# A change to a kernel

A Trainium2 kernel in Tile. Each change is traced through the code before it is run; then its result is given, and at the end why.

## The inputs

From the reference program:

~~~python
D_MODEL = 1024
BATCH = 1
SEQ = 1024
DEPTH = 1
CHUNK = 64
MIX_W = D_MODEL
FOX_W = MIX_W // 2
LRU_W = MIX_W - FOX_W
FOX_HEADS = 8
FOX_HD = FOX_W // FOX_HEADS
LRU_BLOCKS = 8
LRU_BW = LRU_W // LRU_BLOCKS
LRU_C = 8.0
CONV_K = 4
D_FF = 4 * D_MODEL
Q_BLOCK = 128
LN_EPS = 1e-5
DN_ALPHA = (2.0 * DEPTH) ** 0.25
DN_BETA = (8.0 * DEPTH) ** -0.25
Q_OFF = 0
K_OFF = Q_OFF + FOX_W
V_OFF = K_OFF + FOX_W
LX_OFF = V_OFF + FOX_W
LG_OFF = LX_OFF + LRU_W
FG_OFF = LG_OFF + LRU_W
IN_COLS = FG_OFF + FOX_HEADS
kernel_name = "fox_rglru_macaron_deepnorm_block"
_drawn_inputs = setup_inputs
def setup_inputs(seed: int = 0) -> dict:
    key = jax.random.key(seed)
    ks = iter(jax.random.split(key, 32))
    f32 = jnp.float32
    def nrm(shape, scale):
        return jax.random.normal(next(ks), shape, f32) * scale
    d_in, d_ff = D_MODEL ** -0.5, D_FF ** -0.5
    x = jax.random.normal(next(ks), (BATCH, SEQ, D_MODEL), f32)
    w_in = nrm((DEPTH, D_MODEL, IN_COLS), d_in)
    w_in = w_in.at[:, :, V_OFF:V_OFF + FOX_W].multiply(DN_BETA)
    a0 = jax.random.uniform(next(ks), (DEPTH, LRU_W), f32, 0.9, 0.999)
    p = a0 ** (1.0 / LRU_C)
    lru_lambda = jnp.log(p) - jnp.log1p(-p)
    return {
        "x": x,
        "ffn1_w_gate": nrm((DEPTH, D_MODEL, D_FF), d_in),
        "ffn1_w_up": nrm((DEPTH, D_MODEL, D_FF), d_in),
        "ffn1_w_down": nrm((DEPTH, D_FF, D_MODEL), d_ff * DN_BETA),
        "ln1_g": 1.0 + nrm((DEPTH, D_MODEL), 0.02),
        "ln1_b": nrm((DEPTH, D_MODEL), 0.02),
        "w_in": w_in,
        "b_forget": 3.0 + nrm((DEPTH, FOX_HEADS), 0.1),
        "conv_w": nrm((DEPTH, CONV_K, LRU_W), CONV_K ** -0.5),
        "conv_b": nrm((DEPTH, LRU_W), 0.02),
        "rg_wa": nrm((DEPTH, LRU_BLOCKS, LRU_BW, LRU_BW), LRU_BW ** -0.5),
        "rg_ba": nrm((DEPTH, LRU_BLOCKS, LRU_BW), 0.02),
        "rg_wx": nrm((DEPTH, LRU_BLOCKS, LRU_BW, LRU_BW), LRU_BW ** -0.5),
        "rg_bx": nrm((DEPTH, LRU_BLOCKS, LRU_BW), 0.02),
        "lru_lambda": lru_lambda,
        "w_out": nrm((DEPTH, MIX_W, D_MODEL), (MIX_W ** -0.5) * DN_BETA),
        "ln2_g": 1.0 + nrm((DEPTH, D_MODEL), 0.02),
        "ln2_b": nrm((DEPTH, D_MODEL), 0.02),
        "ffn2_w_gate": nrm((DEPTH, D_MODEL, D_FF), d_in),
        "ffn2_w_up": nrm((DEPTH, D_MODEL, D_FF), d_in),
        "ffn2_w_down": nrm((DEPTH, D_FF, D_MODEL), d_ff * DN_BETA),
        "ln3_g": 1.0 + nrm((DEPTH, D_MODEL), 0.02),
        "ln3_b": nrm((DEPTH, D_MODEL), 0.02),
    }
def setup_inputs(seed=0):
    import zlib
    import numpy as np
    out = dict(_drawn_inputs(seed))
    spreads = {}
    factors = {'ln1_g': 2.671,
     'b_forget': 64.0,
     'rg_ba': 30.05,
     'rg_bx': 28.697,
     'ln2_g': 2.831,
     'ln2_b': 2.847,
     'ln3_g': 7.538,
     'ln3_b': 7.769}
    for name, (base, spread) in spreads.items():
        noise = np.random.default_rng([zlib.crc32(name.encode()), seed]).standard_normal(out[name].shape)
        drawn = base * np.exp(spread * noise) if base else spread * noise
        out[name] = __import__('jax').numpy.asarray(drawn.astype(out[name].dtype))
    for name, factor in factors.items():
        out[name] = (out[name] * factor).astype(out[name].dtype)
    return out
~~~

## The kernel

This version passes the check below. Parts that the changes do not touch are left out, as marked.

~~~python
import math
from contextlib import ExitStack, contextmanager, nullcontext
import concourse.bass as bass
import concourse.tile as tile
from concourse import mybir
from concourse._compat import with_exitstack
from concourse.masks import make_identity
F32 = mybir.dt.float32
F32R = mybir.dt.float32r
I32 = mybir.dt.int32
AF = mybir.ActivationFunctionType
ALU = mybir.AluOpType
PSUM = bass.MemoryType.PSUM
DRAM = bass.MemoryType.DRAM
P = 128
D = 1024
T = 1024
FF = 4096
KT = D // P
NT = T // P
H = 512
FOX = 512
HEADS = 8
Q_OFF, K_OFF, V_OFF, LX_OFF, LG_OFF, FG_OFF = 0, 512, 1024, 1536, 2048, 2560
ALPHA = 2.0 ** 0.25
EPS = 1e-5
VW = 256 + 2 * HEADS
PRODUCTS = {
# ... lines 29 to 36 left out
GELU_C = math.sqrt(2.0 / math.pi)
LINE = 64
ENGINES = {mybir.EngineType.PE, mybir.EngineType.DVE, mybir.EngineType.Activation}
EDGE = 56
def f32(ap):
    return ap.bitcast(F32)
class Block:
    def __init__(self, ctx, tc):
# ... lines 45 to 47 left out
        def pool(name, bufs=1, **kw):
            return ctx.enter_context(tc.tile_pool(name=name, bufs=bufs, **kw))
        self.edge = pool("edge", side="right")
        self.edge.tile([P, EDGE], F32, name="edge")
        self.const = pool("const")
        self.rawp = pool("rawp", 2)
# ... lines 54 to 57 left out
        self.ident = self.const.tile([P, P], F32, name="ident")
        make_identity(nc, self.ident)
        self.eps = self.const.tile([P, 1], F32, name="eps")
        nc.vector.memset(self.eps, EPS)
    @contextmanager
    def pool(self, name, bufs=1, **kw):
        with self.tc.tile_pool(name=self.nm(name), bufs=bufs, reuse_waits="tile", **kw) as p:
            yield p
    @contextmanager
    def banks(self):
        with self.pool("bank", 6, space=PSUM) as ps, self.pool("sum", 2, space=PSUM) as xs:
            self.sum_bank = lambda: xs.tile([P, H], F32, tag="x", name=self.nm("x"))
            yield lambda: ps.tile([P, H], F32, tag="b", name=self.nm("b"))
    def issue_behind(self, later, earlier):
        self.tc.add_manual_dep(later.ins, earlier.ins.name, mybir.DependencyInfo(mybir.DependencyClass.NoSync, mybir.DependencyReason.DATA),
                               reason="issue_behind")
    def fetch(self, dst, src):
        if self.fetched is None:
            self.fetched = self.nc.sync.dma_start(dst, src)
        else:
            with self.tc.issue_after(self.fetched.ins):
                self.fetched = self.nc.sync.dma_start(dst, src)
    def row(self):
        return self.rowp.tile([P, D], F32, tag="row", name=self.nm("row"))
    def open_acc(self, src, half):
        if half == 0:
            self.acc = [self.row() for _ in range(NT)]
        for i in range(4 * half, 4 * half + 4):
            self.fetch(self.acc[i], src[i * P:(i + 1) * P, :])
            self.scale_acc(i)
    def scale_acc(self, i):
        self.nc.scalar.activation(self.acc[i], self.acc[i], AF.Copy, scale=ALPHA)
    @contextmanager
    def psum(self):
        with self.pool("psS", 2, space=PSUM) as self.psS, self.pool("psA", 4, space=PSUM) as self.psA:
            yield
    def nm(self, s):
        self.n += 1
        return f"{s}_{self.n}"
    def s_tile(self):
        return self.psS.tile([P, 2, H], F32, tag="s", name=self.nm("s"))
    def s_banks(self):
        s = self.s_tile()
        return iter([s[:, 0, :], s[:, 1, :]]).__next__
    def a_tile(self):
        return self.psA.tile([P, H], F32, tag="a", name=self.nm("a"))
    def raw(self, shape):
        return self.rawp.tile(shape, F32, tag="raw", name=self.nm("raw"))
    def split(self, src, shape, pool, tag):
        nc = self.nc
        hi = pool.tile(shape, F32R, tag=tag, name=self.nm("hi"))
        lo = pool.tile(shape, F32R, tag=tag, name=self.nm("lo"))
        nc.scalar.copy(hi, src)
        nc.vector.tensor_tensor(lo, src, f32(hi), ALU.subtract)
        return hi, lo
    def split_ws(self, src, k):
        hi, lo = (self.wsp.tile([P, 4 * VW], F32R, tag="ws", name=self.nm("w"))[:, 0:D].rearrange("p (k c) -> p k c", k=k) for _ in range(2))
        self.nc.scalar.copy(hi, src)
        self.nc.vector.tensor_tensor(lo, src, f32(hi), ALU.subtract)
        return hi, lo
    def mm3(self, out, lhs, rhs, first, last, goes_on=False):
        mm = self.nc.tensor.matmul
        (ah, al), (bh, bl) = lhs, rhs
        mm(out, ah, bh, start=first, stop=False, skip_group_check=goes_on)
        mm(out, ah, bl, start=False, stop=False, skip_group_check=goes_on)
        mm(out, al, bh, start=False, stop=last, skip_group_check=goes_on)
    def open_xT(self, pool, half):
        self.xT[half] = [[pool.tile([P, 4, H], F32R, tag=f"w{2 * n + l}", name=self.nm("xT")) for l in range(2)] for n in range(2)]
    def x_parts(self, half, k):
        return tuple(t[:, k % 4, :] for t in self.xT[half][k // 4])
    def to_xT(self, i, in_s):
        nc = self.nc
        cols = slice((i % 4) * P, (i % 4 + 1) * P)
        bank = self.s_banks() if in_s else self.a_tile
        for half in range(2):
            xh, xl = (t[:, :, cols] for t in self.xT[i // 4][half])
            pt = self.transposed(self.acc[i], half, bank)
            nc.scalar.copy(xh, pt)
            self.mark = nc.vector.tensor_tensor(xl, pt, f32(xh), ALU.subtract)
        self.scale_acc(i)
    def load_gb(self, g, b, gb):
        for t, v in zip(gb, (g, b)):
            self.fetch(t, bass.AP(tensor=v.tensor, offset=v.offset, ap=[[0, P], [1, D]]))
        self.nc.gpsimd.tensor_scalar(gb[0], gb[0], -1.0, 1.0, op0=ALU.mult, op1=ALU.mult)
        self.gb = gb
    def layer_norm(self, i, done=None):
        nc, v, gb = self.nc, self.nc.vector, self.gb
        a = self.acc[i]
        st = self.small.tile([P, 2, 6], F32, tag="st", name=self.nm("st"))
        for j in range(2):
            v.bn_stats(st[:, j, :], a[:, j * H:(j + 1) * H])
        s = self.small.tile([P, 8], F32, tag="ln", name=self.nm("ln"))
        mv, sd, y, w = s[:, 0:2], s[:, 2:3], s[:, 3:4], s[:, 4:5]
        v.bn_aggr(mv, st)
        v.scalar_tensor_tensor(a, a, mv[:, 0:1], gb[0], op0=ALU.subtract, op1=ALU.mult)
        nc.scalar.activation(sd, mv[:, 1:2], AF.Sqrt, bias=self.eps)
        v.tensor_scalar(w, mv[:, 1:2], EPS, 0.5, op0=ALU.add, op1=ALU.mult)
        v.reciprocal(y, sd)
        v.scalar_tensor_tensor(w, y, w, y, op0=ALU.mult, op1=ALU.mult)
        v.scalar_tensor_tensor(y, w, 1.5, y, op0=ALU.subtract, op1=ALU.mult)
        for ds in (slice(0, H), slice(H, D)) if done else (slice(0, D),):
            v.scalar_tensor_tensor(a[:, ds], a[:, ds], y, gb[1][:, ds], op0=ALU.mult, op1=ALU.add)
            if done:
                done(i, ds)
    def project(self, out, w, half, wsl=slice(0, P)):
        for k in range(KT):
            self.mm3(out, (w[0][:, k, wsl], w[1][:, k, wsl]), self.x_parts(half, k), k == 0, k == KT - 1)
    def down_tile(self, i, f_tiles, scale, halves=(0, 1)):
        ts = slice(i * P, (i + 1) * P)
        for d in halves:
            ds = slice(d * H, (d + 1) * H)
            pa = self.a_tile()
            for n, (h, w) in enumerate(f_tiles):
                self.mm3(pa, tuple(v[:, ts] for v in h), tuple(v[:, ds] for v in w), n == 0, n == len(f_tiles) - 1)
            self.nc.vector.scalar_tensor_tensor(self.acc[i][:, ds], pa, scale, self.acc[i][:, ds], op0=ALU.mult, op1=ALU.add)
    def open_blocks(self, pool, names):
        for n in names:
            t = tuple(pool.tile([P, KT if n == "1" else 4, H], F32R, name=self.nm("A" + n)) for _ in range(2))
            if n == "1":
                self.A["11"] = tuple(v[:, 0:4, :] for v in t)
                self.A["12"] = tuple(v[:, 4:KT, :] for v in t)
            else:
                self.A[n] = t
    def transposed(self, rows, half, bank):
        pt = bank()
        for k in range(4):
            c = (4 * half + k) * P
            self.nc.tensor.transpose(pt[:, k * P:(k + 1) * P], rows[:, c:c + P], self.ident)
        return pt.rearrange("p (k t) -> p k t", t=P)
    def block_parts(self, name, j, src):
        hi, lo = (t[:, :, j * P:(j + 1) * P] for t in self.A[name])
        self.nc.scalar.copy(hi, src)
        self.nc.vector.tensor_tensor(lo, src, f32(hi), ALU.subtract)
    def block_1(self, j, half, rows, bank):
        self.block_parts(("11", "12")[half], j, self.transposed(rows, half, bank))
    def gu_views(self, *ws):
        return [w.rearrange("(k p) f -> p k f", p=P) for w in ws]
    def first_raws(self, *ws):
        raws = [self.raw([P, KT, 2 * P]) for _ in ws]
        def load(half):
            ks = slice(4 * half, 4 * half + 4)
            for r, w in zip(raws, self.gu_views(*ws)):
                self.nc.sync.dma_start(r[:, ks, :], w[:, ks, 0:2 * P])
        return raws, load
    def gate_up(self, wg, wu, h_d, rows, bank, tp, wsp, raws, later=None, aside=None, js=(0, 1, 2, 3)):
        nc, v = self.nc, self.nc.vector
        A = self.A
        def block(dt=F32):
            return wsp.tile([P, 4, P], dt, tag="ws", name=self.nm("ws"))
        def two_blocks():
            return block(F32R), block(F32R)
        def parts(src, to=None):
            hi, lo = to or two_blocks()
            nc.scalar.copy(hi, src)
            v.tensor_tensor(lo, src, f32(hi), ALU.subtract)
            return hi, lo
        def less(x, y):
            t = tp.tile([P, 4, P], F32, tag="t", name=self.nm("t"))
            v.tensor_tensor(t, x, y, ALU.subtract)
            return t
        def quarters(r):
            return r[:, 0:4, 0:P], r[:, 0:4, P:], r[:, 4:KT, 0:P], r[:, 4:KT, P:]
        def weights(pair, view, w):
            r = self.raw([P, KT, 2 * P])
            nc.sync.dma_start(r, view[:, :, pair * 2 * P:(pair + 1) * 2 * P])
            b11, b12, b21, b22 = quarters(r)
            w["11"] = parts(b11)
            w["21"] = parts(b21)
            t1 = less(b12, b11)
            t2 = less(b22, t1)
            w["t2"] = parts(t2)
            w["t1"] = parts(t1)
            w["t3"] = parts(less(b22, b12))
            w["22"] = parts(b22)
            w["t4"] = parts(less(b21, t2))
        def first_pair(g, u):
            both = g, u
            q = {m: quarters(r) for m, r in zip(both, raws)}
            r1, r2 = rows[0:4], rows[4:NT]
            late = []
            def put(to, src):
                hi, lo = to
                nc.scalar.copy(hi, src)
                late.append((lo, src, hi))
            def do(n=1):
                for _ in range(n):
                    lo, src, hi = late.pop(0)
                    v.tensor_tensor(lo, src, f32(hi), ALU.subtract)
            def place(name, j):
                return tuple(x[:, :, j * P:(j + 1) * P] for x in A[name])
            def fill(m, n, src):
                m.w[n] = homes[n, m] if (n, m) in homes else two_blocks()
                put(m.w[n], src)
            homes = {(n, m): two_blocks() for n in ("11", "21", "t1") for m in both}
            t21 = [block() for _ in range(4)]
            t1, t2, t4, t3 = {}, {}, {}, {}
            if later:
                for j in range(4):
                    put(place("11", j), self.transposed(r1[j], 0, bank))
                    do()
                put(place("12", 0), self.transposed(r1[0], 1, bank))
                fill(g, "11", q[g][0])
                do()
                for j in (1, 2):
                    put(place("12", j), self.transposed(r1[j], 1, bank))
                    do()
                fill(u, "11", q[u][0])
                do()
                put(place("12", 3), self.transposed(r1[3], 1, bank))
                do(2)
            else:
                for m in both:
                    fill(m, "11", q[m][0])
                do(2)
            g.sum, u.sum = self.sum_bank(), self.sum_bank()
            g.product("11", "11", g.sum, True)
            t1[g] = less(q[g][1], q[g][0])
            fill(g, "21", q[g][2])
            t1[u] = less(q[u][1], q[u][0])
            do()
            fill(u, "21", q[u][2])
            u.product("11", "11", u.sum, True)
            s = [block() for _ in range(4)]
            fill(g, "t1", t1[g])
            do()
            if later:
                nc.scalar.copy(g.s1, g.sum)
            fill(u, "t1", t1[u])
            do()
            t2[g] = less(q[g][3], t1[g])
            do()
            t2[u] = less(q[u][3], t1[u])
            a22, two = {}, {}
            def add_two(m):
                v.tensor_tensor(m.c[0], two[m], m.s1, ALU.add)
            def put_22(*js):
                for j in js:
                    put(place("22", j), a22[j])
            for n, j in enumerate(js):
                nc.scalar.copy(t21[j], self.transposed(r2[j], 0, bank))
                a22[j] = self.transposed(r2[j], 1, bank)
                if n == (0 if later else 1):
                    nc.scalar.copy(u.s1, u.sum)
                if n:
                    put(place("s1", js[n - 1]), s[js[n - 1]])
                elif not later:
                    nc.scalar.copy(g.s1, g.sum)
                v.tensor_tensor(s[j], a22[j], t21[j], ALU.add)
                if n:
                    do()
            put(place("s1", js[3]), s[js[3]])
            two[g] = g.product("21", "12")
            put_22(js[0])
            do(2)
            two[u] = u.product("21", "12")
            add_two(g)
            if later:
                later()
            put_22(*js[1:])
            g.z = g.product("t1", "s1")
            do(3)
            a11 = [self.transposed(r1[j], 0, bank) for j in range(2)]
            u.z = u.product("t1", "s1")
            add_two(u)
            a11 += [self.transposed(r1[j], 0, bank) for j in (2, 3)]
            for m in both:
                t4[m] = less(q[m][2], t2[m])
            fill(g, "t4", t4[g])
            fill(u, "t4", t4[u])
            do(2)
            nc.scalar.copy(g.s5, g.z)
            four = {g: g.product("t4", "22")}
            def s2(j):
                v.tensor_tensor(s[j], s[j], a11[j], ALU.subtract)
                put(place("s2", j), s[j])
            def s3(j):
                v.tensor_tensor(t21[j], a11[j], t21[j], ALU.subtract)
                put(place("s3", j), t21[j])
            s2(0)
            s3(0)
            s2(1)
            do(2)
            four[u] = u.product("t4", "22")
            nc.scalar.copy(u.s5, u.z)
            s2(2)
            do()
            s2(3)
            do()
            fill(g, "t2", t2[g])
            do()
            fill(u, "t2", t2[u])
            do()
            nc.scalar.copy(g.c[2], four[g])
            g.product("t2", "s2", g.sum)
            s3(1)
            do()
            u.product("t2", "s2", u.sum)
            nc.scalar.copy(u.c[2], four[u])
            s3(2)
            do()
            s3(3)
            do()
            for m in both:
                t3[m] = less(q[m][3], q[m][1])
            a12 = [self.transposed(r1[j], 1, bank) for j in range(4)]
            fill(g, "t3", t3[g])
            do()
            fill(u, "t3", t3[u])
            do()
            fill(g, "22", q[g][3])
            do()
            fill(u, "22", q[u][3])
            do(2)
            def s4(j):
                v.tensor_tensor(s[j], a12[j], s[j], ALU.subtract)
                put(place("s4", j), s[j])
            def add_seven(m):
                v.tensor_tensor(m.c[3], m.sum, m.s5, ALU.add)
                v.tensor_tensor(m.c[2], m.c[2], m.sum, ALU.add)
            nc.scalar.copy(g.u, g.sum)
            s4(0)
            nc.scalar.copy(u.u, u.sum)
            g.product("t3", "s3", g.sum)
            s4(1)
            do()
            for m in both:
                v.tensor_tensor(m.u, m.u, m.s5, ALU.add)
            s4(2)
            do()
            u.product("t3", "s3", u.sum)
            s4(3)
            do()
            add_seven(g)
            do()
            three = {m: m.product("22", "s4") for m in both}
            add_seven(u)
            for m in both:
                v.tensor_tensor(m.c[1], three[m], m.u, ALU.add)
        class Matrix:
            def __init__(m, rows, s1, u, s5):
                m.w, m.s1, m.u, m.s5 = {}, s1, u, s5
                m.c = [r[:, k * H:(k + 1) * H] for k in range(2) for r in rows]
            def product(m, n, a, x=None, new=False):
                if x is None:
                    x, new = bank(), True
                for k in range(4):
                    self.mm3(x, tuple(t[:, k, :] for t in m.w[n]), tuple(t[:, k, :] for t in A[a]), new and k == 0, k == 3, not new)
                return x
            def one(m):
                m.sum = self.sum_bank()
                m.product("11", "11", m.sum, True)
                nc.scalar.copy(m.s1, m.sum)
            def two(m):
                v.tensor_tensor(m.c[0], m.product("21", "12"), m.s1, ALU.add)
            def six(m):
                nc.scalar.copy(m.u, m.product("t2", "s2", m.sum))
            def five(m):
                m.z = m.product("t1", "s1")
                nc.scalar.copy(m.s5, m.z)
            def seven(m):
                v.tensor_tensor(m.c[3], m.product("t3", "s3", m.sum), m.s5, ALU.add)
            def three(m):
                v.tensor_tensor(m.c[1], m.product("22", "s4", m.z), m.u, ALU.add)
            def four(m):
                self.last_copy = nc.scalar.copy(m.c[2], m.product("t4", "22", m.sum))
        def silu(g):
            for t in g:
                nc.scalar.activation(t, t, AF.Silu)
        def halves(r):
            return r[:, 0:H], r[:, H:]
        pending = None
        for pair in range(FF // P // 2):
            if pair == 0:
                g0, h0, first, fifth, g1, h1, u = (self.row() for _ in range(7))
                homes = list(zip(halves(first), halves(first), halves(fifth)))
                gate, up = Matrix((g0, g1), *homes[0]), Matrix((h0, h1), *homes[1])
            else:
                g0, g1, uu, h0, h1, u = (self.row() for _ in range(6))
                gate, up = (Matrix(r, r[1][:, 0:H], x, r[0][:, H:]) for r, x in zip(((g0, g1), (h0, h1)), halves(uu)))
            def finish(pair=pair, g=(g0, g1), h=(h0, h1), u=u):
                for x, y in zip(h, g):
                    v.tensor_tensor(x, x, y, ALU.mult)
                (a11, a21), (a12, a22) = (halves(x) for x in h)
                s5 = g[0][:, 0:H]
                v.tensor_tensor(u[:, 0:H], a11, a22, ALU.add)
                v.tensor_tensor(u[:, H:], a21, a22, ALU.add)
                v.tensor_tensor(s5, a11, a12, ALU.add)
                v.tensor_tensor(a21, a21, a11, ALU.subtract)
                v.tensor_tensor(a12, a12, a22, ALU.subtract)
                d = h_d[pair // 4][:, pair % 4].rearrange("r p t -> p r t")
                for n, t in enumerate((*h, u)):
                    nc.gpsimd.dma_start(d[:, 2 * n:2 * n + 2], t.rearrange("p (r t) -> p r t", r=2))
                return nc.gpsimd.dma_start(d[:, 6], s5)
            def end(pair=pair, finish=finish):
                store = finish()
                if aside is not None and pair == 2:
                    with self.tc.issue_after(store.ins):
                        aside()
            if pair == 0:
                with self.tc.manual_schedule(engines=ENGINES) if later else nullcontext():
                    first_pair(gate, up)
                silu((g0, g1))
# ... lines 460 to 463 left out
            for m in (gate, up):
# ... lines 465 to 469 left out
                def pending(m=m, gate=gate, g=(g0, g1), end=end, last=pair == FF // P // 2 - 1):
                    m.four()
                    if m is gate:
                        silu(g)
                    elif not last:
                        end()
        pending()
        return finish
    def down_ffn(self, wd, h_d, ln, order, vp, wp, finish, src, hooks, tail, homes, after=None):
# ... lines 479 to 481 left out
        with self.pool("dn_gb") as gp, self.pool("dn_b") as bp, self.pool("dn_t", 2) as tp:
# ... lines 483 to 485 left out
            def load(slot):
                if slot >= NQ * len(order):
                    return
                n, q = divmod(slot, NQ)
                idx, (b, c, _), _ = PRODUCTS[order[n]]
                raws[slot] = self.raw([P, 4, H])
                self.fetch(raws[slot], h_d[q][idx].rearrange("f p t -> p f t"))
                for name in (b, c):
                    if name and (name, q) not in blocks:
                        t = blocks[name, q] = places[name].tile([P, 4, H], F32, tag=f"w{q}", name=self.nm("wd"))
                        j = int(name[1]) - 1
                        self.fetch(t, wd_v[int(name[0]) - 1][:, 4 * q:4 * q + 4, j * H:(j + 1) * H])
            def parts(src, home, first):
                if home:
                    t = places[home[0]].tile([P, 4, H], F32R, tag=home[1], name=self.nm("ws"))
                    hi, lo = t[:, 0:2, :], t[:, 2:4, :]
                else:
                    hi, lo = (self.wsp.tile([P, 4 * VW], F32R, tag="ws", name=self.nm("ws"))[:, 0:2 * H]
                              .rearrange("p (k c) -> p k c", k=2) for _ in range(2))
                cast = nc.scalar.copy(hi, src)
                if first:
                    self.issue_behind(self.last_copy, cast)
                self.mark = v.tensor_tensor(lo, src, f32(hi), ALU.subtract)
                return [(hi[:, k, :], lo[:, k, :]) for k in range(2)]
            def operands(n, f):
                q, j = divmod(f, 4)
                k = (f - 4 * NQ + tail) // 2 if n == last else -1
                home = homes[k] if 0 <= k < len(homes) else (None, None)
                b, c, op = ("12", None, None) if n == last and order[n] == 6 else PRODUCTS[order[n]][1]
                x = parts(raws[NQ * n + q][:, j:j + 2, :], home[0], n == f == 0)
                y = blocks[b, q][:, j:j + 2, :]
                if c:
                    t = tp.tile([P, 2, H], F32, tag="t", name=self.nm("t"))
                    v.tensor_tensor(t, y, blocks[c, q][:, j:j + 2, :], op)
                    y = t
                return list(zip(x, parts(y, home[1], n == f == 0)))
            def product(n, f, t, x, y):
                self.mm3(banks[n][t], tuple(p[:, t * P:(t + 1) * P] for p in x), y, f == 0, f == 4 * NQ - 1)
            def add(n, t, m, j, sign):
                a = self.acc[4 * m + t][:, j * H:(j + 1) * H]
                v.scalar_tensor_tensor(a, banks[n][t], 0.5 * sign, a, op0=ALU.mult, op1=ALU.add)
            def adds(n, t):
                return [lambda c=c: add(n, t, *c) for c in PRODUCTS[order[n]][2]]
            def norm(i):
                self.layer_norm(i)
            def rest():
                with self.tc.issue_after(self.mark.ins):
                    finish()
            def open_gb():
                self.load_gb(*ln, [gp.tile([P, D], F32, name=self.nm("gb")) for _ in range(2)])
            tasks = {(0, 3): [rest], (1, 0): [lambda: self.open_acc(src, 0)], (2, 0): [lambda: self.open_acc(src, 1)], (3, 8): [open_gb]}
            for n in range(last):
                for t in range(4):
                    tasks[n + 1, (9 if n < 2 else 2) + t] = adds(n, t)
            if order[last] == 6:
                def sum_6(q):
                    t = blocks["12", q]
                    v.tensor_tensor(t, blocks["11", q], t, ALU.add)
# ... lines 544 to 549 left out
            for n in range(len(order)):
                if n % 2 == 0:
                    banks[n] = [self.a_tile() for _ in range(4)]
                else:
                    s = [self.s_tile() for _ in range(2)]
                    banks[n] = [s[t // 2][:, t % 2, :] for t in range(4)]
# ... lines 556 to 568 left out
            for t in range(4):
                for f, x, y in held:
                    product(last, f, t, x, y)
                for g in adds(last, t):
                    g()
                if after and t == 3:
                    self.layer_norm(4 + t, after)
                else:
                    norm(4 + t)
                    if after:
# ... lines 579 to 581 left out
    def log1p_exp_neg_abs(self, pool, x, shape):
        nc = self.nc
        e, z, z2, s = (pool.tile(shape, F32, name=self.nm("lp")) for _ in range(4))
# ... lines 585 to 596 left out
    def mixer_consts(self, conv_w, conv_b, wa, ba, wx, bx, lam, b_forget, w_in):
        nc, c = self.nc, self.const
        self.cw = c.tile([P, 4, 4], F32, name="cw")
        for k in range(4):
            nc.gpsimd.dma_start(self.cw[:, :, k], conv_w[k].rearrange("(c p) -> p c", p=P))
        vecs, four = [], c.tile([P, 4, 4], F32, name="vecs")
# ... lines 603 to 609 left out
        self.sp2 = c.tile([P, 4], F32, name="sp2")
        self.spm4 = c.tile([P, 4], F32, name="spm4")
# ... lines 612 to 617 left out
        self.gate_raw = c.tile([P, 2, P], F32, name="gate_raw")
        nc.gpsimd.memset(self.gate_raw, 0.0)
        self.bf = c.tile([P, HEADS], F32, name="bf")
        nc.gpsimd.dma_start(self.bf, bass.AP(tensor=b_forget.tensor, offset=b_forget.offset, ap=[[0, P], [1, HEADS]]))
        wr = c.tile([P, KT, HEADS], F32, name="wfr")
        nc.gpsimd.dma_start(wr, w_in.rearrange("(k p) f -> p k f", p=P)[:, :, FG_OFF:FG_OFF + HEADS])
        self.fgz = c.tile([P, HEADS, NT], F32, name="fgz")
        self.wf = wr
        self.tri = c.tile([P, P], F32, name="tri")
        self.ones = c.tile([P, P], F32, name="ones")
        nc.gpsimd.memset(self.ones, 1.0)
        nc.gpsimd.affine_select(self.tri, self.ones, pattern=[[1, P]], compare_op=ALU.is_ge, fill=0.0, base=0, channel_multiplier=-1)
    def gate_w(self, c, tp):
        raw = self.gate_raw
        for n, src in enumerate(self.gate_src):
            for b in range(2):
                self.nc.gpsimd.dma_start(raw[b * 64:(b + 1) * 64, n, b * 64:(b + 1) * 64], src[b, c])
        return self.split(raw, [P, 2, P], tp, "gw")
    def lru(self, c, half, s, tp, mix, state, between):
        nc, v = self.nc, self.nc.vector
        def tmp(tag, shape=(P, H), dt=F32):
            return tp.tile(list(shape), dt, tag=tag, name=self.nm(tag))
        zx = tp.tile([P, H + LINE], F32, tag="zx", name=self.nm("zx"))[:, 0:H + 3]
        if half == 0:
            v.memset(zx[:, 0:3], 0.0)
        else:
            v.tensor_copy(zx[:, 0:3], state["z"])
        nc.scalar.copy(zx[:, 3:], s[:, 0, :])
        if half == 0:
            state["z"] = self.small.tile([P, 3], F32, tag="zc", name=self.nm("zc"))
# ... lines 648 to 652 left out
        uh, ul = tmp("ua", dt=F32R), tmp("ue", dt=F32R)
        nc.scalar.copy(uh, u)
        v.tensor_tensor(ul, u, f32(uh), ALU.subtract)
        g = tmp("g")
# ... lines 657 to 679 left out
        v.tensor_tensor(tg, tg, t, ALU.mult)
        v.tensor_tensor_scan(e, a, tg, 0.0 if half == 0 else state["h"], ALU.mult, ALU.add)
        if half == 0:
            state["h"] = self.small.tile([P, 1], F32, tag="hc", name=self.nm("hc"))
            v.tensor_copy(state["h"], e[:, H - 1:H])
        v.scalar_tensor_tensor(g, g, -0.5, e, op0=ALU.mult, op1=ALU.mult)
        hs = slice(half * H, (half + 1) * H)
        nc.scalar.copy(mix[0][:, hs], g)
        v.tensor_tensor(mix[1][:, hs], g, f32(mix[0][:, hs]), ALU.subtract)
    def forget(self):
# ... lines 690 to 706 left out
        self.cum_d = self.dram.tile([HEADS, T], F32, name="cum_d")
        nc.sync.dma_start(self.cum_d.rearrange("h (i t) -> (h i) t", t=P), ct)
    def columns(self, w_in, *offs):
        r = self.raw([P, 2, KT, P])
        for n, off in enumerate(offs):
            self.nc.sync.dma_start(r[:, n], w_in.rearrange("(k p) f -> p k f", p=P)[:, :, off:off + P])
        return [self.split_ws(r[:, n], KT) for n in range(2)]
    def mixer_in(self, w_in, lw, qw, later):
        nc = self.nc
        wv = w_in.rearrange("(k p) f -> p k f", p=P)
        self.q_d, self.k_d = (self.dram.tile([HEADS // 2, 2, P, T], F32, name=f"{n}_d") for n in "qk")
        self.v_d = self.dram.tile([HEADS, T, P], F32, name="v_d")
        self.mix_lru = []
        with self.tc.tile_pool(name="lru_t", bufs=1, reuse_waits="tile") as tp, \
                self.tc.tile_pool(name="lru_g", bufs=4, reuse_waits="tile") as gp, \
                self.tc.tile_pool(name="ev", bufs=3, reuse_waits="tile") as ev:
            def lru_half(c, half):
                s = self.s_tile()
                self.project(s[:, 0, :], lw[0], half)
                self.project(s[:, 1, :], lw[1], half)
                for g in later[:2]:
                    g()
                self.lru(c, half, s, tp, mix, state, lambda: qk_half(c, half))
            def qk_half(c, half):
                s = self.s_tile()
                hs = slice(half * H, (half + 1) * H)
                for n in range(2):
                    self.project(s[:, n, :], qw[n], half)
                for g in later[2:]:
                    g()
                later.clear()
                for n, (scale, dst) in enumerate(zip((-0.125, 1.0), (self.q_d, self.k_d))):
                    hl = [ev.tile([P, H], F32R, tag="ev", name=self.nm("ev")) for _ in range(2)]
# ... lines 740 to 743 left out
            def v_tile(i):
                pa = self.a_tile()
                ts = slice((i % 4) * P, (i % 4 + 1) * P)
                width = VW if cc == 0 else 256
                for k in range(KT):
                    wh, wl = (w[:, k % 4, :] for w in vw[k // 4])
# ... lines 750 to 753 left out
                if cc == 0:
                    z = self.fgz[:, :, i]
                    nc.vector.tensor_tensor(z, pa[:, 256:256 + HEADS], self.bf, ALU.add)
                    nc.vector.tensor_tensor(z, z, pa[:, 256 + HEADS:VW], ALU.add)
                free = {3: "u", 4: "ua", 5: "ue"}.get(i) if cc else None
                hl = (tp if free else ev).tile([P, 4, 2, 64], F32R, tag=free or "ev", name=self.nm("evv"))
                pv = pa[:, 0:256].rearrange("p (h d) -> p h d", h=4)
                for par in range(2):
                    hi, lo = hl[:, par::2, par, :], hl[:, par::2, 1 - par, :]
                    both = (nc.scalar.copy(hi, pv[:, par::2, :]),
                            nc.vector.tensor_tensor(lo, pv[:, par::2, :], f32(hi), ALU.subtract))
                    if i == NT - 3:
                        self.marks = both
                nc.gpsimd.dma_start(self.v_d[4 * cc:4 * cc + 4, i * P:(i + 1) * P].rearrange("h t d -> t h d"),
                                  f32(hl.rearrange("p h l d -> p h (l d)")))
            for c in range(4):
                mix = tuple(self.hp.tile([P, T], F32R, tag="h", name=self.nm("mix")) for _ in range(2))
                self.mix_lru.append(mix)
                if c == 0:
                    with self.tc.issue_after(self.mark.ins):
                        state = {"w": self.gate_w(c, gp)}
                else:
                    state = {"w": self.gate_w(c, gp)}
                if c:
# ... lines 778 to 787 left out
                for g in range(2):
                    ks = slice(4 * g, 4 * g + 4)
                    hi, lo = (self.wsp.tile([P, 4, VW], F32R, tag="ws", name=self.nm("wv")) for _ in range(2))
                    nc.scalar.copy(hi[:, :, 0:256], r[:, ks, :])
                    nc.vector.tensor_tensor(lo[:, :, 0:256], r[:, ks, :], f32(hi[:, :, 0:256]), ALU.subtract)
                    if cc == 0:
                        f = hi[:, :, 256:VW]
                        nc.scalar.copy(f[:, :, 0:HEADS], self.wf[:, ks, :])
                        nc.vector.tensor_tensor(f[:, :, HEADS:], self.wf[:, ks, :], f32(f[:, :, 0:HEADS]), ALU.subtract)
                    vw.append((hi, lo))
# ... lines 798 to 801 left out
    def out_w(self, w_out, row0):
        wv = w_out.rearrange("(f p) d -> p f d", p=P)
        for c in range(2):
            r = self.raw([P, 2, D])
            f0 = row0 // P + 2 * c
            self.nc.sync.dma_start(r, wv[:, f0:f0 + 2, :])
            for j in range(2):
                yield tuple(t[:, 0, :] for t in self.split_ws(r[:, j:j + 1, :], 1))
    def attention(self, w_out, mixp, ln, normed):
# ... lines 811 to 816 left out
        with self.pool("att_p", 3) as pp, self.pool("att_t", 1) as tp, self.pool("att_pt", 6) as ptp, self.pool("att_qk", 2, side="right") as qkp:
            def load(h):
                vt = qkp.tile([P, NT, P], F32R, tag="v", name=self.nm("v"))
                cum = qkp.tile([P, T], F32, tag="cum", name=self.nm("cum"))
                q, kh, kl = (qkp.tile([P, T], F32R, tag=t, name=self.nm(t)) for t in ("q", "kh", "kl"))
# ... lines 822 to 832 left out
            def probs(h, i):
# ... lines 834 to 836 left out
                s = self.s_tile()
                for bank in range((n + H - 1) // H):
                    c1 = min(max(n - bank * H, 256), H)
                    cols = slice(bank * H, bank * H + c1)
                    mm(s[:, bank, 0:c1], q[:, ts], kh[:, cols], start=True, stop=False)
                    scores = mm(s[:, bank, 0:c1], q[:, ts], kl[:, cols], start=False, stop=True)
                sf = s.rearrange("p b c -> p (b c)")
                p = pp.tile([P, T], F32, tag="p", name=self.nm("p"))
                nc.gpsimd.affine_select(cum[:, ts], cum[:, ts], pattern=[[-1, P]], compare_op=ALU.is_ge, fill=1e30, base=0, channel_multiplier=1)
                m = self.small.tile([P, 4], F32, tag="m", name=self.nm("m"))
                v.tensor_tensor_reduce(p[:, 0:n], sf[:, 0:n], cum[:, 0:n], 1.0, 3e38, ALU.add, ALU.min, m[:, 1:2])
# ... lines 848 to 852 left out
            def to_pT(h, i, p):
                if i % 2:
                    pts[h, i // 2] = [tuple(ptp.tile([P, 4, 256], F32R, tag="pt", name=self.nm("pt")) for _ in range(2))
                                      for _ in range((i + 4) // 4)]
                for g in range((i + 4) // 4):
# ... lines 858 to 863 left out
                    hi, lo = (x[:, 0:w, (i % 2) * P:(i % 2 + 1) * P] for x in pts[h, i // 2][g])
                    nc.scalar.copy(hi, pav)
                    v.tensor_tensor(lo, pav, f32(hi), ALU.subtract)
                if h > LAST and h % 2 and i % 2 == 0:
                    r = inv[:, h - 1:h + 1, i:i + 2]
                    v.reciprocal(r, sums[:, h - 1:h + 1, i:i + 2])
                    nc.gpsimd.tensor_copy(self.gate_raw.rearrange("p u (b d) -> p u b d", b=2),
                                          r.rearrange("p b u -> p u b").unsqueeze(3).to_broadcast([P, 2, 2, 64]))
            def values(h, qt):
# ... lines 873 to 877 left out
                for j in range(last + 1):
                    ps = slice(P, 256) if j == last else slice(0, 256)
                    for l in range(2):
                        mm(pv[:, ps], vt[:, j, :], pts[h, qt][j // 4][l][:, j % 4, ps], start=j == 0 and l == 0, stop=j == last and l == 1)
                cols = slice(qt * 256, (qt + 1) * 256)
                t = outs[h // 2]
                nc.scalar.copy(t[rows, cols], pv[rest, 0:256])
                v.tensor_tensor(t[rows, cols], t[rows, cols], pv[rows, 0:256], ALU.add)
                if b:
# ... lines 887 to 891 left out
                    hi, lo = (x[:, cols] for x in mixes[h // 2])
                    nc.scalar.copy(hi, t[:, cols])
                    (nc.gpsimd if LAST < h < HEADS - 1 else v).tensor_tensor(lo, t[:, cols], f32(hi), ALU.subtract)
                    if qt == 0 and h < HEADS - 1:
                        for l in range(2):
                            nc.gpsimd.dma_start(mix_d[h // 2][l], f32(mixes[h // 2][l]))
            heads, pts, ps, outs, mixes = {}, {}, {}, {}, {}
            mix_d = [self.dram.tile([2, P, T], F32, name=f"mix{c}_d") for c in range(3)]
# ... lines 900 to 903 left out
            MIXES = 40, 50, 52
            fill = [(i, d) for i in range(NT) for d in range(2)]
            AHEAD, LAST = 3, 4
            def due(n):
                return [u for u in (n - AHEAD, n - AHEAD + 1) if 0 <= u < len(units) and u + AHEAD - (u >= LAST * NT) == n]
            heads[0] = load(0)
            def out_tile():
                i, d = tiles.pop(0)
                self.down_tile(i, list(zip(mix + [mixes[3]], w_fox)), 1.0, (d,))
                if d:
                    self.layer_norm(i)
                    normed(i)
            for n in range(len(units) + AHEAD + 1):
                if n < len(units):
                    h, i = units[n]
                    if i == 5 and h < 6 or (h, i) == (6, 6):
                        heads[h + 1] = load(h + 1)
                    if i == NT - 1:
                        if h % 2 == 0:
                            outs[h // 2] = tp.tile([P, T], F32, tag="o", name=self.nm("o"))
                        else:
                            mixes[h // 2] = tuple(mixp.tile([P, T], F32R, tag="h", name=self.nm("mix")) for _ in range(2))
# ... lines 926 to 928 left out
                for m in due(n - 1):
                    h, i = units[m]
                    if i % 2 == 0:
                        values(h, i // 2)
                        if h == HEADS - 1:
                            tiles += [(i + 1, 0), (i + 1, 1), (i, 0), (i, 1)]
                if fill and (n < 2 or n % 8 in (2, 3, 4)):
                    i, d = fill.pop(0)
                    with self.tc.issue_after(scores.ins) if n < 3 else nullcontext():
                        self.down_tile(i, lru_tiles, 1.0, (d,))
                if 45 <= n < 53 and n % 2:
                    w_fox.append(next(w_steps))
                if n in MIXES:
                    mix.append(tuple(self.hp.tile([P, T], F32R, tag="h", name=self.nm("mix")) for _ in range(2)))
                    for l in range(2):
                        nc.sync.dma_start(f32(mix[-1][l]), mix_d[len(mix) - 1][l])
                    if len(mix) == 3:
                        self.load_gb(*ln, [self.hp.tile([P, T], F32, tag="h", name=self.nm("gb")) for _ in range(2)])
# ... lines 947 to 957 left out
):
# ... lines 959 to 961 left out
    h_d = [[blk.dram.tile([7, 4, P, H], F32, name=f"h{n}{q}_d") for q in range(4)] for n in range(2)]
    x2_d = blk.dram.tile([T, D], F32, name="x2_d")
    REST = ("s1", "s2", "s4", "s3")
    with blk.pool("xl", side="right") as xl, blk.pool("x1") as x1, blk.pool("gu_t", 4) as tp, blk.pool("x22") as x22, \
            blk.pool("gu_ws", 16) as wsp, blk.banks() as bank, ExitStack() as inner:
        blk.open_blocks(x1, ("1",))
        blk.open_blocks(x22, ("22",))
        blk.open_blocks(xl, ("s3", "s1", "s2"))
        rows = [blk.row() for _ in range(4)]
        x2 = inner.enter_context(ExitStack())
        xp = x2.enter_context(blk.pool("x2", 4, side="right"))
        rows += [xp.tile([P, D], F32, tag="x2", name=blk.nm("x2")) for _ in range(4)]
        def open_s4():
            x2.close()
            blk.open_blocks(inner.enter_context(blk.pool("s4", side="right")), ("s4",))
        raws, load = blk.first_raws(ffn1_w_gate[0], ffn1_w_up[0])
        warm = bank()
        for _ in range(12):
            nc.tensor.transpose(warm[:, 0:P], blk.ident, blk.ident)
        for i in range(NT):
# ... lines 982 to 984 left out
            nc.sync.dma_start(rows[i], xf[i * P:(i + 1) * P, :])
        finish = blk.gate_up(ffn1_w_gate[0], ffn1_w_up[0], h_d[0], rows, bank, tp, wsp, raws, open_s4, lambda: blk.mixer_consts(
            conv_w[0], conv_b[0], rg_wa[0], rg_ba[0], rg_wx[0], rg_bx[0], lru_lambda[0], b_forget[0], w_in[0]))
    with blk.psum():
# ... lines 989 to 992 left out
            def hooks(norm):
                def xT(i, in_s):
                    return lambda: blk.to_xT(i, in_s)
                def columns(*offs):
                    return lambda: first.append(blk.columns(w_in[0], *offs))
                n = [lambda i=i: norm(i) for i in range(4)]
                return {
                    (5, 0): [lambda: blk.open_xT(vp, 0)], (5, 7): [n[0]], (5, 11): [n[1], xT(0, False)], (5, 15): [xT(1, False)],
                    (6, 3): [n[2]], (6, 7): [n[3], xT(2, True)], (6, 11): [xT(3, True)], (6, 13): [columns(LX_OFF, LG_OFF)], (7, 2): [columns(Q_OFF, K_OFF)],
                }
# ... lines 1003 to 1009 left out
        tiles, out_tile = blk.attention(w_out[0], mp, (ln2_g[0], ln2_b[0]),
                      lambda i: nc.gpsimd.dma_start(x2_d[(i + 4) % NT * P:((i + 4) % NT + 1) * P, :], blk.acc[i]))
# ... lines 1012 to 1016 left out
        for j in range(4):
            bank = blk.s_banks()
            for half in range(2):
                blk.block_1(j, half, rows[j], bank)
            if tiles:
                out_tile()
        while tiles:
            out_tile()
        left.close()
    with blk.pool("xl") as xl, blk.pool("gu_t", 4) as tp, blk.banks() as bank:
        blk.open_blocks(xl, REST)
        raws, load = blk.first_raws(ffn2_w_gate[0], ffn2_w_up[0])
        with tc.issue_after(blk.last_load.ins):
            load(0)
            load(1)
        finish = blk.gate_up(ffn2_w_gate[0], ffn2_w_up[0], h_d[1], rows, bank, tp, wsp, raws, js=(3, 2, 1, 0))
    right.close()
    with blk.psum(), blk.pool("dn_ws", 10) as blk.wsp, blk.pool("dn_v", side="right") as vp, blk.pool("dn_w", side="right") as wp:
        def store(i, ds=slice(0, D)):
            t = (i + 4) % NT
            nc.sync.dma_start(out[0, t * P:(t + 1) * P, ds], blk.acc[i][:, ds])
        def hooks(norm):
            n = [lambda i=i: (norm(i), store(i)) for i in range(4)]
            return {(5, 7): [n[0]], (5, 13): [n[1]], (6, 15): n[2:]}
# ... lines 1041 to 1043 left out
_INS = ['x', 'ffn1_w_gate', 'ffn1_w_up', 'ffn1_w_down', 'ln1_g', 'ln1_b', 'w_in', 'b_forget', 'conv_w', 'conv_b',
        'rg_wa', 'rg_ba', 'rg_wx', 'rg_bx', 'lru_lambda', 'w_out', 'ln2_g', 'ln2_b',
        'ffn2_w_gate', 'ffn2_w_up', 'ffn2_w_down', 'ln3_g', 'ln3_b']
_OUTS = [((1, T, D), 'float32')]
def kernel(**inputs):
# ... lines 1049 to 1055 left out
    for name in _INS:
        a = _np.ascontiguousarray(inputs[name])
        arrays[f"in_{name}_dram"] = a
        args.append(nc.dram_tensor(f"in_{name}_dram", a.shape, _mybir.dt.from_np(a.dtype), kind="ExternalInput").ap())
    for i, (shape, dtype) in enumerate(_OUTS):
        dt = _mybir.dt.from_np(_np.dtype(dtype))
        args.append(nc.dram_tensor(f"out_{i}_dram", shape, dt, kind="ExternalOutput").ap())
# ... lines 1063 to 1067 left out
~~~

## The check

Each version is built for the chip and then run in the instruction-level simulator with its race detector on. The run must end, and the outputs must be finite and agree with the reference within bounds. A version can fail by a data race, a semaphore race, a deadlock, NaN or inf, wrong values, a read of memory that it has not written, or a refusal by the build. The simulator fills memory that was never written with NaN and refuses most reads of bytes that still belong to an earlier tile. Tile gives a tile its slot at its first write; tiles of one tag take their slots in the order in which the code first writes them, while other ready work may be reordered; a deadlock over slots is found when the kernel is built.

## Change 1, to the kernel above

~~~diff
--- before.py
+++ after.py
@@ -237,8 +237,8 @@
             late = []
             def put(to, src):
                 hi, lo = to
-                nc.scalar.copy(hi, src)
                 late.append((lo, src, hi))
+                return nc.scalar.copy(hi, src)
             def do(n=1):
                 for _ in range(n):
                     lo, src, hi = late.pop(0)
@@ -247,7 +247,7 @@
                 return tuple(x[:, :, j * P:(j + 1) * P] for x in A[name])
             def fill(m, n, src):
                 m.w[n] = homes[n, m] if (n, m) in homes else two_blocks()
-                put(m.w[n], src)
+                return put(m.w[n], src)
             homes = {(n, m): two_blocks() for n in ("11", "21", "t1") for m in both}
             t21 = [block() for _ in range(4)]
             t1, t2, t4, t3 = {}, {}, {}, {}
@@ -278,11 +278,11 @@
             fill(u, "21", q[u][2])
             u.product("11", "11", u.sum, True)
             s = [block() for _ in range(4)]
-            fill(g, "t1", t1[g])
+            casts = [fill(g, "t1", t1[g])]
             do()
             if later:
                 nc.scalar.copy(g.s1, g.sum)
-            fill(u, "t1", t1[u])
+            casts += [fill(u, "t1", t1[u])]
             do()
             t2[g] = less(q[g][3], t1[g])
             do()
@@ -294,14 +294,18 @@
                 for j in js:
                     put(place("22", j), a22[j])
             for n, j in enumerate(js):
-                nc.scalar.copy(t21[j], self.transposed(r2[j], 0, bank))
+                copy = nc.scalar.copy(t21[j], self.transposed(r2[j], 0, bank))
+                if n == 1 and not later:
+                    for cast in casts:
+                        self.issue_behind(cast, copy)
                 a22[j] = self.transposed(r2[j], 1, bank)
-                if n == (0 if later else 1):
+                if n == 0 and later:
                     nc.scalar.copy(u.s1, u.sum)
                 if n:
                     put(place("s1", js[n - 1]), s[js[n - 1]])
-                elif not later:
-                    nc.scalar.copy(g.s1, g.sum)
+                if n == 1 and not later:
+                    for m in both:
+                        self.issue_behind(nc.scalar.copy(m.s1, m.sum), copy)
                 v.tensor_tensor(s[j], a22[j], t21[j], ALU.add)
                 if n:
                     do()
~~~

### Trace

1. The diff, hunk by hunk.
- Hunk 1: `put` appends to `late` first, then returns the ScalarE copy. No buffer changes.
- Hunk 2: `fill` returns that copy.
- Hunk 3: the two `"t1"` fills are kept in `casts`. They read `t1[g]`, `t1[u]` (pool `gu_t`, tag `t`, 4 slots) and first write the hi tiles of `homes["t1", m]` (pool `gu_ws`, tag `ws`, 16 slots).
- Hunk 4: only when `later` is None. At `n == 1` both casts get a NoSync edge to the copy into `t21[js[1]]`; the copies `m.s1 <- m.sum` (PSUM pool `sum`, 2 slots) both move to `n == 1`, each with an edge to the same copy.

2. Hunks 1 and 2. The list append emits no instruction, so the traced sequence is unchanged. The return value has `.ins`, as `cast = nc.scalar.copy(hi, src)` in `down_ffn` is already handed to `issue_behind`. Closed.

3. First FFN, `later = open_s4`. `n == 0 and later` equals the old `n == (0 if later else 1)`; the old `elif not later` never fired; both new branches carry `not later`. This call traces the same instructions.

4. Second FFN, `later` None, `js=(3, 2, 1, 0)`, ordinary scheduling (`nullcontext()`). `n == 1` gives `j = 2`, so `copy` is the first write of `t21[2]`. `issue_behind(later, earlier)` passes `later.ins` and `earlier.ins.name`; its use `issue_behind(self.last_copy, cast)` in `down_ffn` and `issue_after` agree that the first argument follows the second. So the `t1` casts, written before the loop, now issue behind the `t21[2]` copy.

5. Moved reads of `m.sum`. Writers: `g.product("11", "11", g.sum, True)` and the same for `u`, both before the loop. The readers of `m.s1` are `add_two(g)` and `add_two(u)`, after the loop; the next accumulation, `g.product("t2", "s2", g.sum)`, is later still. The copies stay between writer and reader, and a ScalarE read of PSUM into SBUF is legal. No race or unwritten read here.

6. Is there a data cycle? The `t21[2]` copy reads `self.transposed(r2[2], 0, bank)`, which reads `rows` and `ident` only. It does not use a `t1` part. The `bank` tag: trip 0 takes two banks (one freed by the `t21[3]` copy, one held as `a22[3]`), trip 1 takes the third of 6. No cycle through data or PSUM.

7. Is there a cycle through the `ws` tag? The order of the `tile()` calls puts `homes` (12 tiles) before `t21`, but that order gives no slot; tiles of one tag are first written in the order in which the code writes them. First writes of `ws` tiles in the `not later` branch:
- `fill(m, "11")` twice: hi g11 (1), hi u11 (2); `do(2)`: lo g11 (3), lo u11 (4).
- `fill(g, "21")`: hi (5); `do()`: lo (6); `fill(u, "21")`: hi (7).
- `fill(g, "t1")`: hi (8); `do()` pops lo u21 (9).
- `fill(u, "t1")`: hi (10); `do()` pops lo g t1 (11); the next `do()` pops lo u t1 (12).
- Trip 0, j = 3: `t21[3]` (13), `s[3]` (14).
- Trip 1, j = 2: `t21[2]` (15), `s[2]` (16).
- Trip 2, j = 1: `t21[1]` (17), `s[1]` (18). Last trip, j = 0: (19), (20).

8. The counts against 16 slots. Writes 17 to 20 need four released slots; tiles 1 to 4 are released after the two `"11"` products, which depend on nothing delayed. Capacity alone fits, so no shortage of slots arises. The binding of `wsp` for the second call is partly left out; it is one pool and one tag `ws` for `block` and `two_blocks` in any case.

9. Order, not capacity. Write 8 (hi g t1) and write 10 (hi u t1) are the casts. The code writes them before write 15, so under the tag rule write 15 cannot take place before 8 and 10. The new edges demand that 8 and 10 issue after `copy`, which is write 15. Further, writes 11 and 12, `v.tensor_tensor(lo, src, f32(hi), ALU.subtract)`, read the cast outputs and also precede 13, 14 and 15 in the tag's order. The chain: cast (8) waits for `copy` (15); `copy` waits for its turn behind 8, 10, 11, 12; 11 waits for the data of cast 8. Each waits on another.

10. Does any line break the chain? All 20 tiles come from `wsp.tile([P, 4, P], dt, tag="ws", ...)`; the dtype differs (F32R or F32) but the tag does not. `homes` only creates tiles and writes nothing, so the `t1` tiles hold no slot before their casts. The backward edge in the passing `down_ffn` differs: `self.last_copy` writes `m.c[2]`, a row tile, while `cast` writes another pool's tile, so no shared tag order is reversed there, and it lends no support. Whether Tile rederives the tag order after a manual edge, the Trainium skill does not say; the stated rule is code order. On that rule the cycle is present whatever the schedule, and the build finds it.

11. The edges on the `m.s1` copies. They point backwards in the code to `copy`, written just above them, so they agree with program order. `m.s1` is a half of the row tile `first`; formerly g's half was written first (n = 0), then u's; now g then u again within `for m in both`. The row tag's order among `first`, `fifth`, `g0` is kept, since the other first writes come after the loop.

12. Tag `t`. `t1[g]`, `t1[u]`, `t2[g]`, `t2[u]` fill the 4 slots; `t2` reads `t1` directly and needs no cast. `t4` needs `t1` released, which would follow the casts and the lo writes. This adds no cycle of its own. If the order were honoured, values would be unchanged, because every lo write and `product("t1", "s1")` keeps its data edge to the cast.

13. Weighing. Hunks 1 to 3 and the first FFN are neutral; the moved PSUM reads are ordered by data edges; space is unchanged. The one fault is the pair `self.issue_behind(cast, copy)`, which reverses first writes 8 and 10 against 15 inside one tag. It is met at build, before any simulation. The remaining doubt is a scheduler that lets a manual edge reorder first writes in a tag, in which case the version would be correct. The forecast is a deadlock over slot order, reported when the kernel is built.

Verdict before the run: it deadlocks (chance of passing: 30 in 100).

### Result

The version deadlocked.

~~~text
DeadlockException: Deadlock detected!
Tile raw_2167_12475 (needed by I-12476, InstDMACopy from kernel.py::222) is waiting for a slot of tag 'raw' of pool 'rawp' (bufs=2); all of that tag's slots are held by raw_2082_12027, raw_2083_12028.
Tile b_2123_12148 (needed by I-12149, InstMatmult from kernel.py::185) is waiting for a slot of tag 'b' of pool 'bank_2072' (bufs=6); all of that tag's slots are held by b_2117_12106, b_2118_12112, b_2119_12118, b_2120_12124, b_2121_12134, b_2122_12140.
Tile t_2133_12246 (needed by I-12247, InstTensorTensor from kernel.py::216) is waiting for a slot of tag 't' of pool 'gu_t_2071' (bufs=4); all of that tag's slots are held by t_2109_12074, t_2110_12077, t_2115_12101, t_2116_12104.
If the tiles on a line above must be live at the same time, raise bufs= for their tag or give some of them another tag.
  line 1067, in kernel: with _tile.TileContext(nc) as tc:
~~~

## Trying a fix

Step 9 found it. b_2117 to b_2122 are three trips' banks, t_2109 to t_2116 are t1 and t2; b_2123, t_2133 and raw_2167 wait downstream. The repair must write the "t1" parts after the t21[js[1]] copy, keeping both edges, without extra slots.

~~~diff
--- before.py
+++ after.py
@@ -279,10 +279,10 @@
             u.product("11", "11", u.sum, True)
             s = [block() for _ in range(4)]
-            casts = [fill(g, "t1", t1[g])]
-            do()
             if later:
+                fill(g, "t1", t1[g])
+                do()
                 nc.scalar.copy(g.s1, g.sum)
-            casts += [fill(u, "t1", t1[u])]
-            do()
+                fill(u, "t1", t1[u])
+                do()
             t2[g] = less(q[g][3], t1[g])
             do()
@@ -297,6 +297,7 @@
                 copy = nc.scalar.copy(t21[j], self.transposed(r2[j], 0, bank))
                 if n == 1 and not later:
-                    for cast in casts:
-                        self.issue_behind(cast, copy)
+                    for m in both:
+                        self.issue_behind(fill(m, "t1", t1[m]), copy)
+                    do(2)
                 a22[j] = self.transposed(r2[j], 1, bank)
                 if n == 0 and later:
~~~

In the second FFN the `ws` order becomes eight "11" and "21" parts, `t21[3]`, `s[3]`, `t21[2]`, four "t1" parts, then `s[2]`. Both edges now point backwards. The total stays 20 first writes over 16 slots, with the four "11" parts released, and the four `t` tiles are freed before `t4`. The `late` list empties in matching order, and the `later` branch is as before. The left-out binding of `wsp` and the moved `m.s1` copies remain small risks. Chance of passing: 88 in 100.

The patched version passed the check.

The run confirms that with the `"t1"` parts written after the `t21[2]` copy the build finishes and the outputs pass (the patched version was not run on a chip). It is a cure that keeps both edges; it gives up the place of the `"t1"` casts and subtractions ahead of the loop. "The four `t` tiles are freed before `t4`" is false: `t1` only, since `fill(g, "t2", t2[g])` reads `t2` later.

## Why change 1 failed

The rule that decides is the check's own: tiles of one tag are first written in code order, and a manual edge that makes an earlier first write wait for a later one closes a cycle, whatever the number of slots. Before the change these lines were safe because no edge of the code ran against that order: both `"t1"` fills stood ahead of the loop, and the copy followed them.

On a chip. The build stops while the instructions are being ordered, so no program exists and nothing reaches a chip.

The trace in hindsight. The forecast was right. Step 9 decided it, on the count of step 7, which holds: casts at 8 and 10, the `t21[2]` copy at 15. Step 1 is false on one point that does not bear on the result: it says that both copies `m.s1 <- m.sum` move to `n == 1`, but with `later` None the copy of `u.s1` was already there and only moves behind the `put`; only that of `g.s1` changes trip. The result settles the doubt of steps 10 and 13: the manual edge does not reorder first writes within the tag, and the patched version, whose casts are written after the copy, passes with the same edges. The `m.s1` edges that step 11 judged harmless passed with it. The trace did not foresee that the message would list tags `raw`, `b` and `t` instead of `ws`: step 6 stopped at the third bank of tag `b`, step 12 counted tag `t` as full and put the wait of `t4` behind the casts but did not expect it in the message, and no step treated `raw`. Step 6 also says that the `t21[3]` copy frees its bank, which is false in this build: the message lists `b_2117` as held, because that copy is write 13 and is itself stuck behind the casts. Step 8 rested on left-out lines for the binding of `wsp`, and step 11 judged the row tag's order without the left-out lines of later pairs.

To carry over. When a manual ordering edge makes an instruction wait for one written later in the code, check whether both are first writes of tiles of one tag, and number those writes in code order. If the new order is wanted, write the lines in that order. A deadlock message may name only the other tags that fill up behind the cycle.
